# A change to a kernel

A Trainium2 kernel in Tile. Each change is traced through the code before it is run; then its result is given, and at the end why.

## The inputs

From the reference program:

~~~python
D_MODEL = 1024
BATCH = 1
SEQ = 4096
DEPTH = 1
D_MIX = D_MODEL
D_POOL = D_MIX // 4
POOL_WINDOWS = (2, 4, 8, 16)
N_POOL_GROUPS = len(POOL_WINDOWS)
POOL_GROUP = D_POOL // N_POOL_GROUPS
D_RWKV = D_MIX - D_POOL
HEAD_SIZE = 64
N_RWKV_HEADS = D_RWKV // HEAD_SIZE
D_DECAY_LORA = 64
D_AAA_LORA = 64
D_GATE_LORA = 128
D_RWKV_IN = 3 * D_RWKV + D_DECAY_LORA + D_AAA_LORA + D_GATE_LORA
D_IN = D_POOL + D_RWKV_IN
N_GROUPS = 4
EXPERTS_PER_GROUP = 8
N_EXPERTS = N_GROUPS * EXPERTS_PER_GROUP
TOP_K = 2
D_EXPERT = D_MODEL // 4
ROW_BLOCK = 128
LN_EPS = 1e-5
LNX_EPS = 64e-5
DEEPNORM_ALPHA = (2.0 * DEPTH) ** 0.25
DEEPNORM_BETA = (8.0 * DEPTH) ** -0.25
kernel_name = "hybrid_pool_rwkv7_hiermoe_deepnorm"
_drawn_inputs = setup_inputs
def setup_inputs(seed: int = 0) -> dict:
    key = jax.random.key(seed)
    ks = jax.random.split(key, 28)
    nrm = lambda k, shape, scale: jax.random.normal(k, shape, jnp.float32) * scale
    L = DEPTH
    return {
        "x": nrm(ks[0], (BATCH, SEQ, D_MODEL), 1.0),
        "w_in": nrm(ks[1], (L, D_MODEL, D_IN), D_MODEL ** -0.5),
        "pool_w": nrm(ks[2], (L, N_POOL_GROUPS, POOL_GROUP, POOL_GROUP), POOL_GROUP ** -0.5),
        "pool_scale": 1.0 + nrm(ks[3], (L, D_POOL), 0.1),
        "mu_shift": jax.random.uniform(ks[4], (L, D_RWKV_IN), jnp.float32),
        "w0": jnp.linspace(-6.0, -1.0, D_RWKV, dtype=jnp.float32)[None, :] + nrm(ks[5], (L, D_RWKV), 0.1),
        "w_up": nrm(ks[6], (L, D_DECAY_LORA, D_RWKV), 0.1),
        "a0": nrm(ks[7], (L, D_RWKV), 0.1),
        "a_up": nrm(ks[8], (L, D_AAA_LORA, D_RWKV), 0.1),
        "g_up": nrm(ks[9], (L, D_GATE_LORA, D_RWKV), D_GATE_LORA ** -0.5),
        "k_k": 0.85 + nrm(ks[10], (L, D_RWKV), 0.05),
        "k_a": 1.0 + nrm(ks[11], (L, D_RWKV), 0.05),
        "r_k": nrm(ks[12], (L, N_RWKV_HEADS, HEAD_SIZE), 0.1),
        "lnx_g": 1.0 + nrm(ks[13], (L, D_RWKV), 0.1),
        "lnx_b": nrm(ks[14], (L, D_RWKV), 0.01),
        "w_out": nrm(ks[15], (L, D_MIX, D_MODEL), D_MIX ** -0.5 * DEEPNORM_BETA),
        "ln1_g": 1.0 + nrm(ks[16], (L, D_MODEL), 0.05),
        "ln1_b": nrm(ks[17], (L, D_MODEL), 0.01),
        "router_group": nrm(ks[18], (L, D_MODEL, N_GROUPS), D_MODEL ** -0.5),
        "router_group_b": nrm(ks[19], (L, N_GROUPS), 0.01),
        "router_expert": nrm(ks[20], (L, D_MODEL, N_EXPERTS), D_MODEL ** -0.5),
        "router_expert_b": nrm(ks[21], (L, N_EXPERTS), 0.01),
        "exp_gate": nrm(ks[22], (L, N_EXPERTS, D_MODEL, D_EXPERT), D_MODEL ** -0.5),
        "exp_up": nrm(ks[23], (L, N_EXPERTS, D_MODEL, D_EXPERT), D_MODEL ** -0.5),
        "exp_down": nrm(ks[24], (L, N_EXPERTS, D_EXPERT, D_MODEL), D_EXPERT ** -0.5 * DEEPNORM_BETA),
        "ln2_g": 1.0 + nrm(ks[25], (L, D_MODEL), 0.05),
        "ln2_b": nrm(ks[26], (L, D_MODEL), 0.01),
    }
def setup_inputs(seed=0):
    import zlib
    import numpy as np
    out = dict(_drawn_inputs(seed))
    spreads = {}
    factors = {'w_up': 3.054,
     'a0': 4.183,
     'k_k': 20.528,
     'k_a': 3.122,
     'lnx_b': 8.0,
     'ln1_b': 3.724,
     'router_group_b': 21.635,
     'router_expert_b': 25.343,
     'ln2_b': 5.611}
    for name, (base, spread) in spreads.items():
        noise = np.random.default_rng([zlib.crc32(name.encode()), seed]).standard_normal(out[name].shape)
        drawn = base * np.exp(spread * noise) if base else spread * noise
        out[name] = __import__('jax').numpy.asarray(drawn.astype(out[name].dtype))
    for name, factor in factors.items():
        out[name] = (out[name] * factor).astype(out[name].dtype)
    return out
~~~

## The kernel

This version passes the check below. Parts that the changes do not touch are left out, as marked.

~~~python
import math
from contextlib import ExitStack
import concourse.bass as bass
from concourse import mybir
F32 = mybir.dt.float32
F32R = mybir.dt.float32r
I32 = mybir.dt.int32
AF = mybir.ActivationFunctionType
OP = mybir.AluOpType
PSUM = bass.MemoryType.PSUM
D = 1024
S = 4096
KD = D // 128
NPAIR = 6
SEG = 512
# ... lines 16 to 21 left out
def phase_project(tc, A, rkv, lora, mixT):
# ... lines 23 to 28 left out
    with ExitStack() as ctx:
        cst = ctx.enter_context(tc.tile_pool(name="pj_c", bufs=1))
        wst = ctx.enter_context(tc.tile_pool(name="pj_w", bufs=2))
        xp = ctx.enter_context(tc.tile_pool(name="pj_x", bufs=3))
        xtp = ctx.enter_context(tc.tile_pool(name="pj_xt", bufs=2))
        zp = ctx.enter_context(tc.tile_pool(name="pj_z", bufs=3))
        pacc = ctx.enter_context(tc.tile_pool(name="pj_acc", bufs=4, space=PSUM))
        ptr = ctx.enter_context(tc.tile_pool(name="pj_tr", bufs=3, space=PSUM))
        ident = cst.tile([128, 128], F32, name="pj_id")
        identity(nc, ident)
# ... lines 39 to 60 left out
        H = 16
# ... lines 62 to 69 left out
        wpool = ctx.enter_context(tc.tile_pool(name="pj_wr", bufs=1))
        for g in range(2):
# ... lines 72 to 74 left out
            def load_x(t):
                hi = xtp.tile([128, KD, SEG], F32R, name="xhi")
                lo = xtp.tile([128, KD, SEG], F32R, name="xlo")
                for q in range(QS):
                    xq = xp.tile([128, D], F32, name="xq")
                    nc.sync.dma_start(xq, x[t * SEG + q * 128:t * SEG + (q + 1) * 128, :])
                    qs = slice(q * 128, (q + 1) * 128)
                    for k0 in range(0, KD, 4):
                        pt = ptr.tile([128, 4, 128], F32, name="pt")
                        for k in range(4):
                            nc.tensor.transpose(pt[:, k, :], xq[:, (k0 + k) * 128:(k0 + k + 1) * 128], ident)
                        nc.scalar.activation(hi[:, k0:k0 + 4, qs], pt, AF.Copy)
                        nc.vector.tensor_tensor(lo[:, k0:k0 + 4, qs], pt, hi[:, k0:k0 + 4, qs].bitcast(F32),
                                                op=OP.subtract)
                xts[t] = (hi, lo)
            load_x(0)
            whi, wlo = [], []
            for i, (kind, c0, ix) in enumerate(ct):
# ... lines 93 to 100 left out
            for t in range(NT):
                if t + 1 < NT:
                    load_x(t + 1)
                xhi, xlo = xts.pop(t)
                later = {}
                for i, (kind, c0, ix) in enumerate(ct):
                    if i in later:
                        later.pop(i)()
# ... lines 109 to 113 left out
                    tok = slice(t * SEG, (t + 1) * SEG)
                    if kind == "p":
                        zb = zp.tile([128, H + SEG], F32, name="pzb", bufs=1)
                        nc.gpsimd.tensor_copy(zb[:, :H], pcar[:, ix, :])
                        nc.scalar.activation(zb[:, H:], ps, AF.Copy)
                        nc.gpsimd.tensor_copy(pcar[:, ix, :], zb[:, SEG:])
                        W = H + SEG
                        a = zp.tile([128, W], F32, name="pa", bufs=1)
                        b = zp.tile([128, W], F32, name="pb", bufs=1)
                        nc.vector.tensor_tensor(a[:, 1:], zb[:, 1:], zb[:, :W - 1], op=OP.add)
                        if ix == 0:
                            nc.vector.tensor_tensor(b[64:, 3:], a[64:, 3:], a[64:, 1:W - 2], op=OP.add)
                            nc.vector.tensor_copy(b[:64, 3:], a[:64, 3:])
                        else:
                            nc.vector.tensor_tensor(b[:, 3:], a[:, 3:], a[:, 1:W - 2], op=OP.add)
                            nc.vector.tensor_tensor(a[:, 7:], b[:, 7:], b[:, 3:W - 4], op=OP.add)
                            nc.vector.tensor_tensor(b[64:, 15:], a[64:, 15:], a[64:, 7:W - 8], op=OP.add)
# ... lines 131 to 138 left out
                        def mix(ix=ix, m=m, tok=tok):
                            pp = pacc.tile([128, SEG], F32, name="acc")
                            nc.tensor.matmul(pp, lhsT=pw[:, ix, :], rhs=m, start=True, stop=True)
                            po = zp.tile([128, SEG], F32, name="po", bufs=1)
                            nc.scalar.activation(po, pp, AF.Copy, scale=psc[:, ix:ix + 1])
                            nc.sync.dma_start(mixT[ix * 128:(ix + 1) * 128, tok], po)
# ... lines 145 to 148 left out
                    nc.scalar.activation(zm[:, 1:], ps, AF.Copy, scale=muc[:, ix:ix + 1])
# ... lines 150 to 156 left out
                        nc.scalar.activation(zo[:64], zo[:64], AF.Tanh)
                    else:
                        nc.scalar.activation(zo, zo, AF.Tanh, scale=0.5)
                        nc.vector.tensor_scalar(zo, zo, 0.5, 0.5, op0=OP.mult, op1=OP.add)
                    zh = zp.tile([128, 2, SEG], F32R, name="zh", bufs=1)
                    nc.scalar.activation(zh[:, 0, :], zo, AF.Copy)
                    nc.vector.tensor_tensor(zh[:, 1, :], zo, zh[:, 0, :].bitcast(F32), op=OP.subtract)
                    nc.sync.dma_start(lora[ix - 18][:, :, tok], zh.bitcast(F32))
TT = 256
NC = TT // 64
# ... lines 167 to 187 stand in the diff
        def load(n):
            t, g = divmod(n, 2)
            u = units[n] = {}
            tok = slice(t * TT, (t + 1) * TT)
            def get(j):
                x = u["rkv"[j]] = (un if j == 2 else ld).tile([128, 3, TT], F32, name="ld_" + "rkv"[j])
                nc.sync.dma_start(x, rkv[j][:, 3 * g:3 * g + 3, tok])
            get(0)
            get(1)
            if g == 0:
# ... lines 198 to 206 left out
        lo, up = slice(0, 64), slice(64, 128)
        rc, ac = (lo, up), (up, lo)
        def split(name, src):
# ... lines 210 to 215 left out
            nc.scalar.activation(h, w, AF.Copy)
            nc.vector.tensor_tensor(l, w, h.bitcast(F32), op=OP.subtract)
            if n == 64:
                nc.vector.memset(l[64:].bitcast(F32), 0.0)
            return h, l
        brief = ctx.enter_context(ExitStack())
        stg = brief.enter_context(tc.tile_pool(name="rw_w", bufs=1))
        first = load(0)
        for _ in first:
            pass
# ... lines 226 to 232 stand in the diff
        nc.vector.memset(ones2, 0.0)
        nc.vector.memset(avg, 0.0)
        for h, hs in enumerate((lo, up)):
            nc.vector.memset(ones[hs, hs], 1.0)
            nc.vector.memset(ones2[hs, h:h + 1], 1.0)
            nc.vector.memset(avg[hs, hs], 1.0 / 64)
        nc.vector.tensor_tensor(cen, ident, avg, op=OP.subtract)
        masks = []
        for j in range(2):
            mask = cst.tile([128, 128], F32, name=f"mask{j}")
            nc.gpsimd.memset(mask, 1.0)
            for hs in (lo, up):
                for cs, b in ((ac[j], -1), (rc[j], 0)):
                    nc.gpsimd.affine_select(out=mask[hs, cs], in_=mask[hs, cs], compare_op=OP.is_ge, fill=0.0, base=b,
                                            pattern=[[1, 64]], channel_multiplier=-1)
            masks.append(mask)
        smask = cst.tile([128, NC, 64], F32, name="smask")
# ... lines 250 to 263 left out
        rows = stg.tile([len(vecs) * NPAIR, 128], F32, name="rows")
        for i, m in enumerate(vecs):
            ap = A[m] if len(A[m].shape) == 2 else A[m].rearrange("l h d -> l (h d)")
            nc.sync.dma_start(rows[i * NPAIR:(i + 1) * NPAIR], ap.rearrange("l (c p) -> (l c) p", p=128))
        ps = ptr.tile([128, len(vecs), NPAIR], F32, name="tr")
        nc.tensor.transpose(ps.rearrange("p a b -> p (a b)"), rows, ident[:len(vecs) * NPAIR, :len(vecs) * NPAIR])
# ... lines 270 to 272 left out
        ka1 = cst.tile([128, NPAIR], F32, name="ka1")
        for x in (hw0, ha0, ka2):
            nc.vector.tensor_scalar(x, x, 0.5, None, op0=OP.mult)
        nc.vector.tensor_scalar(ka1, ka2, -1.0, 1.0, op0=OP.mult, op1=OP.add)
        P65 = cst.tile([128, CP, 65], F32, name="p65")
        nc.vector.memset(P65[:, :, 0:1], 1.0)
        def zeroed(name, shape, n):
            out = []
            for i in range(n):
                t = cst.tile(shape, F32, name=f"{name}{i}")
# ... lines 283 to 291 stand in the diff
        ch = ctx.enter_context(tc.tile_pool(name="rw_h", bufs=2))
        po = ctx.enter_context(tc.tile_pool(name="rw_o", bufs=1))
        def gate(t):
            lor[t][2] = ld.tile([128, 2, TT], F32R, name="lgt")
            nc.sync.dma_start(lor[t][2].bitcast(F32), lora[1][:, :, t * TT:(t + 1) * TT])
            yield
        flat = lambda x: x.rearrange("p a b -> p (a b)")
        ck = lambda x: flat(x).rearrange("p (c t) -> p c t", t=64)
        half = lambda x, j: x.rearrange("p (q j) t -> p q j t", j=2)[:, :, j]
        trio = lambda dt=F32: ptr.tile([128, 3, 128], dt, name="tr")
        duo = lambda: ptr.tile([128, 2, TT], F32, name="tr")
        def prep(n):
            t, g = divmod(n, 2)
            u = units[n]
            r, k = u["r"], u["k"]
            lw, la, _ = lor[t]
            thw = pr.tile([128, 3, TT], F32, name="thw")
            tha = pr.tile([128, 3, TT], F32, name="tha")
            kx = pr.tile([128, 3, TT], F32, name="kx")
            sq = pr.tile([128, 3, TT], F32, name="sq")
            for p in range(3):
                q = 3 * g + p
                qs = slice(q * 128, q * 128 + 128)
                ps = duo()
                for i, (w, x) in enumerate(((wup, lw), (aup, la))):
# ... lines 317 to 319 left out
                nc.scalar.activation(tha[:, p, :], ps[:, 1, :], AF.Tanh, bias=ha0[:, q:q + 1], scale=0.5)
                yield
            nc.scalar.activation(thw, thw, AF.Copy, bias=1.0)
            yield
            for p in range(3):
                q = 3 * g + p
                nc.scalar.activation(kx[:, p, :], k[:, p, :], AF.Copy, scale=kkc[:, q:q + 1])
            yield
            nc.scalar.activation(sq, kx, AF.Square)
            yield
            for p in range(3):
                nc.vector.tensor_tensor_scan(thw[:, p, :], flat(smask), thw[:, p, :], 0.0, op0=OP.mult, op1=OP.add)
            yield
            rt = po.tile([128, 3, TT], F32, name="ysq")[:2]
# ... lines 334 to 340 stand in the diff
            yield
            rn = pr.tile([96, 32], F32, name="rn", bufs=2)
            for f in range(2):
# ... lines 344 to 352 stand in the diff
            pc = u["pc"] = un.tile([128, CP], F32, name="pc", bufs=4)
            nc.scalar.activation(pc, P65[:, :, 64], AF.Copy)
            yield
            nc.scalar.activation(pin, ck(thw), AF.Exp, scale=CDEC)
            yield
            k2 = u["k2"] = thw
            for p in range(3):
                q = 3 * g + p
                nc.scalar.activation(k2[:, p, :], tha[:, p, :], AF.Identity, bias=ka1[:, q:q + 1], scale=ka2[:, q:q + 1])
            yield
            AR = u["AR"] = un.tile([128, CP, 128], F32, name="ar")
            for j in range(2):
                nc.vector.tensor_tensor(half(AR, j)[:, :, rc[j]], half(ck(r), j), half(P65, j)[:, :, 1:], op=OP.mult)
                yield
            for j in range(2):
                nc.vector.tensor_tensor(half(AR, j)[:, :, ac[j]], half(ck(kx), j), half(P65, j)[:, :, :64], op=OP.mult)
                yield
            nc.vector.scalar_tensor_tensor(tha, tha, 1.0, kx, op0=OP.add, op1=OP.mult)
            yield
# ... lines 372 to 394 stand in the diff
            g = n % 2
            u = units[n]
            r, v, k2 = u["r"], u["v"], u["k2"]
            for p in range(3):
                q = 3 * g + p
                nc.vector.scalar_tensor_tensor(k2[:, p, :], r[:, p, :], rkc[:, q:q + 1], k2[:, p, :],
                                               op0=OP.mult, op1=OP.mult)
            yield
            bv = u["bv"] = un.tile([128, 3, TT], F32, name="bv", bufs=4)
            for p0, m in ((0, 2), (2, 1)):
                ps = duo()
                for p in range(m):
                    nc.tensor.matmul(ps[:, p, :], lhsT=ones, rhs=k2[:, p0 + p, :], start=True, stop=True)
                nc.vector.tensor_tensor(bv[:, p0:p0 + m, :], ps[:, :m, :], v[:, p0:p0 + m, :], op=OP.mult)
                yield
        def invert(n, rn):
            e = nc.gpsimd
            G = pr.tile([96, 32, 32], F32, name="gi")
            for f in range(2):
                for b in range(2):
                    o = slice(b * 32, b * 32 + 32)
                    q = f * 48 + b * 24
                    nc.sync.dma_start(G[q:q + 24], gsc[n].rearrange("h i s t -> (h i) s t")[:, o, o])
            Dh = units[n]["D"] = pr.tile([96, 16, 32], F32, name="db", bufs=2)
            e.tensor_tensor(Dh, eye, rn.unsqueeze(1).to_broadcast([96, 16, 32]), op=OP.mult)
            e.tensor_tensor(G, G, rn.unsqueeze(1).to_broadcast([96, 32, 32]), op=OP.mult)
            tmp = pr.tile([96, 256], F32, name="tmp")
            for x in range(31):
                a, b = x // 2 + 1, 31 - x
                tm = tmp[:, :a * b].rearrange("p (a b) -> p a b", b=b)
                e.tensor_tensor(tm, Dh[:, :a, x:x + 1].to_broadcast([96, a, b]),
                                G[:, x, x + 1:].unsqueeze(1).to_broadcast([96, a, b]), op=OP.mult)
# ... lines 427 to 545 stand in the diff
            nc.scalar.activation(ysq, Y, AF.Square)
            yield
            nc.vector.tensor_reduce(ss, ysq, axis=mybir.AxisListType.X, op=OP.add)
            yield
            va = po.tile([128, NH], F32, name="va")
            yi = po.tile([128, NH], I32, name="yi")
            ra = po.tile([128, NH], F32, name="ra")
            tm = po.tile([128, NH], F32, name="tm")
            nc.vector.tensor_scalar(va, ss, 1.0 / 64, 64e-5, op0=OP.mult, op1=OP.add)
# ... lines 555 to 557 left out
            for _ in range(3):
# ... lines 559 to 563 left out
            nc.vector.tensor_tensor(Y, Y, ra.unsqueeze(2).to_broadcast([128, NH, 64]), op=OP.mult)
            yield
            yT = po.tile([128, 3, TT], F32, name="yT")
            for p in range(3):
                q = 3 * g + p
                ps = ptr.tile([128, TT], F32, name="tr")
                for c in range(NC // 2):
                    nc.tensor.transpose(ps[:, c * 128:c * 128 + 128], flat(Y[:, 6 * c + 2 * p:6 * c + 2 * p + 2, :]), ident)
# ... lines 572 to 575 left out
            for p0, m in ((0, 2), (2, 1)):
                ps = duo()
                for p in range(m):
                    q = 3 * g + p0 + p
                    for i, (a, b) in enumerate(((0, 0), (0, 1), (1, 0))):
                        nc.tensor.matmul(ps[:, p, :], lhsT=gup[a][:, q * 128:q * 128 + 128], rhs=lor[t][2][:, b, :],
                                         start=i == 0, stop=i == 2)
                nc.vector.tensor_tensor(yT[:, p0:p0 + m, :], yT[:, p0:p0 + m, :], ps[:, :m, :], op=OP.mult)
                if p0:
                    nc.sync.dma_start(mixT[256 + 384 * g:256 + 384 * g + 384, t * TT:(t + 1) * TT]
                                      .rearrange("(a p) t -> p a t", p=128), yT)
                    units.pop(n)
                yield
        pieces = []
# ... lines 590 to 600 stand in the diff
            if n:
                put(load(n), ST * (n - 3), LOAD)
            if n % 2 == 0:
                put(gate(n // 2), ST * (n + 1), GATE)
            put(prep(n), ST * (n - 2), PREP)
            put(bonus(n), ST * (n - 2), BONUS)
# ... lines 607 to 614 stand in the diff
NG = 4
EG = 8
CAP = 4096
PAD = 128
BPE = CAP // 128
LAG = 1
BATCHES = [4] * 7 + [3, 1]
GIVEN = [4] * 2 + [3] * 14 + [2] * 16
def bcast_row(ap, n):
    return bass.AP(tensor=ap.tensor, offset=ap.offset, ap=[[0, 128], [1, n]])
def phase_out(tc, A, mixT, hrow, acc, tab, firstd, pland):
    nc = tc.nc
    x = A["x"].rearrange("b s d -> (b s) d")
    with ExitStack() as ctx:
        wop = ctx.enter_context(tc.tile_pool(name="o_wo", bufs=1))
        cst = ctx.enter_context(tc.tile_pool(name="o_c", bufs=1))
        wst = ctx.enter_context(tc.tile_pool(name="o_w", bufs=2))
        mp = ctx.enter_context(tc.tile_pool(name="o_m", bufs=3))
        hp = ctx.enter_context(tc.tile_pool(name="o_h", bufs=3))
        sm = ctx.enter_context(tc.tile_pool(name="o_s", bufs=2))
        pacc = ctx.enter_context(tc.tile_pool(name="o_pa", bufs=4, space=PSUM))
        ptr = ctx.enter_context(tc.tile_pool(name="o_pt", bufs=2, space=PSUM))
        prt = ctx.enter_context(tc.tile_pool(name="o_pr", bufs=2, space=PSUM))
# ... lines 638 to 640 left out
        def load(q):
# ... lines 642 to 646 left out
            nc.scalar.activation(mh, m, AF.Copy)
# ... lines 648 to 654 left out
        for k in range(KD):
# ... lines 656 to 659 left out
            nc.scalar.activation(h, ws, AF.Copy)
# ... lines 661 to 663 left out
        ident = cst.tile([128, 128], F32, name="o_id")
        identity(nc, ident)
        before = cst.tile([128, 128], F32, name="before")
# ... lines 667 to 683 left out
        ii = cst.tile([128, NE], I32, name="ii")
        nc.gpsimd.iota(ii, pattern=[[1, NE]], base=0, channel_multiplier=0)
        iof = cst.tile([128, NE], F32, name="iof")
        nc.vector.tensor_copy(iof, ii)
# ... lines 688 to 703 left out
        def first(QB, eq, pos, n):
            t = sm.tile([128, QB, n], F32, name=f"first{n}")
            nc.vector.tensor_tensor(t, eq, iom[:, EG - n:].unsqueeze(1).to_broadcast([128, QB, n]), op=OP.mult)
            nc.vector.tensor_reduce(pos, t, axis=mybir.AxisListType.X, op=OP.min)
            nc.vector.tensor_scalar(pos, pos, float(n), None, op0=OP.add)
        def onehot(QB, out, pos, n):
            nc.vector.tensor_tensor(out, iof[:, :n].unsqueeze(1).to_broadcast([128, QB, n]),
                                    pos.unsqueeze(2).to_broadcast([128, QB, n]), op=OP.is_equal)
# ... lines 712 to 731 left out
        def plan():
# ... lines 733 to 735 left out
            sq = [128, NE, NE]
            nc.vector.tensor_tensor(gt, key.unsqueeze(1).to_broadcast(sq), key.unsqueeze(2).to_broadcast(sq), op=OP.is_gt)
# ... lines 738 to 782 left out
        def route(q0, QB, L):
            q1 = lambda t: t.unsqueeze(2)
# ... lines 785 to 789 left out
            gmb = q1(gm).to_broadcast([128, QB, NG])
# ... lines 791 to 800 left out
            nc.vector.tensor_tensor(el, L[:, :, NG:].rearrange("p q (g e) -> p q g e", e=EG),
                                    G1.unsqueeze(3).to_broadcast([128, QB, NG, EG]), op=OP.mult)
# ... lines 803 to 805 left out
            for s in range(2):
# ... lines 807 to 809 left out
                nc.vector.tensor_tensor(eq, es, q1(m).to_broadcast([128, QB, EG]), op=OP.is_equal)
# ... lines 811 to 819 left out
            W = sm.tile([128, QB, 2], F32, name="W")
# ... lines 821 to 825 left out
            nc.vector.reciprocal(W[:, :, 0], den)
            nc.vector.tensor_tensor(W[:, :, 1], W[:, :, 0], d, op=OP.mult)
            E = [sm.tile([128, QB, NE], F32, name=f"E{s}") for s in range(2)]
            for s in range(2):
                nc.vector.tensor_tensor(E[s].rearrange("p q (g e) -> p q g e", e=EG),
                                        G1.unsqueeze(3).to_broadcast([128, QB, NG, EG]),
                                        O[s].unsqueeze(2).to_broadcast([128, QB, NG, EG]), op=OP.mult)
            both = sm.tile([128, QB, NE], F32, name="both")
# ... lines 834 to 844 left out
            row = sm.tile([128, 2, QB, 2], I32, name="row")
            for s in range(2):
# ... lines 847 to 853 left out
                for q in range(QB):
                    nc.gpsimd.iota(row[:, s, q, 0:1], pattern=[[0, 1]], base=(q0 + q) * 128, channel_multiplier=1)
                nc.vector.tensor_copy(row[:, s, :, 1].bitcast(F32), W[:, :, s])
                for q in range(QB):
                    st = nc.gpsimd.indirect_dma_start(
                        out=tab, out_offset=bass.IndirectOffsetOnAxis(ap=ids[:, s, q, :], axis=0),
                        in_=row[:, s, q, :], in_offset=None)
                    for other in scat:
                        tc.declare_no_dep(st.ins, other.ins, reason="another place of the table")
                    scat.append(st)
            if q0 + QB == NQ - BATCHES[-1]:
# ... lines 865 to 867 left out
        def product(q, n):
            mh, ml, xt, h = state[q]
            ns = slice(n * 512, n * 512 + 512)
            ps = pacc.tile([128, 512], F32, name="o_ps")
            for k in range(KD):
                for i, (a, w) in enumerate(((mh, wh), (ml, wh), (mh, wl))):
# ... lines 874 to 876 left out
        def norm(q):
# ... lines 878 to 882 left out
            nc.scalar.activation(ah, h, AF.Copy, scale=ALPHA)
            nc.sync.dma_start(acc[t0:t0 + 128, :], ah)
        def turn(q):
            h = state[q][3]
            hT = hp.tile([128, KD, 128], F32, name="hT")
            for k0 in range(0, KD, 4):
                pt = ptr.tile([128, 4, 128], F32, name="o_pt")
                for k in range(4):
                    nc.tensor.transpose(pt[:, k, :], h[:, (k0 + k) * 128:(k0 + k + 1) * 128], ident)
                nc.scalar.activation(hT[:, k0:k0 + 4, :], pt, AF.Copy)
            state[q] = hT
        def logits(q):
            hT = state.pop(q)
            if q in begin:
                state["L"] = q, begin[q], sm.tile([128, begin[q], NG + NE], F32, name="L")
            q0, QB, L = state["L"]
# ... lines 899 to 901 left out
            nc.vector.tensor_tensor(L[:, q - q0, :], pl, br, op=OP.add)
            if q == q0 + QB - 1:
                state["route"] = route(q0, QB, L)
                next(state["route"])
        begin = {sum(BATCHES[:i]): n for i, n in enumerate(BATCHES)}
        for q in range(NQ + LAG + 1):
# ... lines 908 to 916 left out
            if 0 <= q - LAG - 1 < NQ:
                if q - LAG - 1 in begin and q > LAG + 1:
                    next(state["route"])
                logits(q - LAG - 1)
        next(state["route"])
        tc.no_sync_barrier()
        plan()
def ln_rows(nc, sm, h, leps, g, b):
    st = sm.tile([128, 2, 6], F32, name="ln_st")
    for n in range(2):
        nc.vector.bn_stats(st[:, n, :], h[:, n * 512:n * 512 + 512])
    mv = sm.tile([128, 2], F32, name="ln_mv")
    nc.vector.bn_aggr(mv, st)
    rs = sm.tile([128, 1], F32, name="ln_rs")
    nc.scalar.activation(rs, mv[:, 1:2], AF.Ln, bias=leps)
    nc.scalar.activation(rs, rs, AF.Exp, scale=-0.5)
    nc.vector.scalar_tensor_tensor(h, h, mv[:, 0:1], g, op0=OP.subtract, op1=OP.mult)
    nc.vector.scalar_tensor_tensor(h, h, rs, b, op0=OP.mult, op1=OP.add)
DE = 256
NF = DE // 128
def phase_moe(tc, A, hrow, acc, tab, firstd, pland):
# ... lines 938 to 944 left out
    with ExitStack() as ctx:
        cst = ctx.enter_context(tc.tile_pool(name="m_c", bufs=1))
        wst = ctx.enter_context(tc.tile_pool(name="m_ws", bufs=4))
        wsp = [ctx.enter_context(tc.tile_pool(name=f"m_w{i}", bufs=1)) for i in range(2)]
        xp = ctx.enter_context(tc.tile_pool(name="m_x", bufs=2))
        hp = ctx.enter_context(tc.tile_pool(name="m_h", bufs=2))
        pg = ctx.enter_context(tc.tile_pool(name="m_pg", bufs=3, space=PSUM))
        py = ctx.enter_context(tc.tile_pool(name="m_py", bufs=3, space=PSUM))
        ptr = ctx.enter_context(tc.tile_pool(name="m_pt", bufs=2, space=PSUM))
        ident = cst.tile([128, 128], F32, name="m_id")
        identity(nc, ident)
# ... lines 956 to 959 left out
        one = lambda ap: ap.rearrange("e p k f -> (e p) k f")
        shape = {"g": [128, KD, DE], "u": [128, KD, DE], "d": [128, NF, D]}
        def fetch(r, behind=()):
# ... lines 963 to 969 left out
            eng2.dma_start(ix[:, :GIVEN[r]], one(te[ds2, :, :GIVEN[r], :]))
            hi, lo = {}, {}
            for n, src in (("g", wg), ("u", wu), ("d", wd)):
                hi[n] = wsp[r % 2].tile(shape[n], F32R, name="wh_" + n)
                lo[n] = wsp[r % 2].tile(shape[n], F32R, name="wl_" + n)
                half = shape[n][1] // 2
                for s in (slice(0, half), slice(half, 2 * half)):
                    w = wst.tile([128, half, shape[n][2]], F32, name="ws")
                    eng.dma_start(w, one(src[ds, :, s, :]))
                    with ExitStack() as es:
                        for ins in behind:
                            es.enter_context(tc.issue_after(ins))
                        nc.scalar.activation(hi[n][:, s], w, AF.Copy)
                        nc.vector.tensor_tensor(lo[n][:, s], w, hi[n][:, s].bitcast(F32), op=OP.subtract)
            return ix, hi, lo
# ... lines 985 to 992 left out
        def turn(xg, store):
            for k0 in range(0, KD, 4):
                pt = ptr.tile([128, 4, 128], F32, name="m_pt")
                for k in range(4):
                    nc.tensor.transpose(pt[:, k, :], xg[:, (k0 + k) * 128:(k0 + k + 1) * 128], ident)
                store(slice(k0, k0 + 4), pt)
        last = []
        def rows(r, ix):
            xh = xp.tile([128, KD, KM * 128], F32R, name="xh", bufs=1)
            xl = xp.tile([128, KD, KM * 128], F32R, name="xl", bufs=1)
            for b in range(GIVEN[r]):
                bs = slice(b * 128, (b + 1) * 128)
                def store(ks, pt):
                    last[:] = [nc.scalar.activation(xh[:, ks, bs], pt, AF.Copy).ins,
                               nc.vector.tensor_tensor(xl[:, ks, bs], pt, xh[:, ks, bs].bitcast(F32),
                                                       op=OP.subtract).ins]
                turn(gather(ix[:, b]), store)
            return xh, xl
        def hidden(r, hi, lo, xh, xl):
            N = 128 * GIVEN[r]
            out = []
            for f in range(NF):
                fs = slice(f * 128, (f + 1) * 128)
                ps = []
                for n in "gu":
                    p = pg.tile([128, 512], F32, name="p_gu")
                    for k in range(KD):
                        for i, (a, c) in enumerate(((hi[n], xh), (hi[n], xl), (lo[n], xh))):
# ... lines 1021 to 1028 left out
                nc.scalar.activation(a[:, :N], sg[:, :N], AF.Copy)
# ... lines 1030 to 1032 left out
        def weigh(ps, ix):
            y = hp.tile([128, D], F32, name="y")
            for n, p in enumerate(ps):
                nc.scalar.activation(y[:, n * 512:n * 512 + 512], p, AF.Copy, scale=ix[:, 1:2].bitcast(F32))
            scatter(ix, y)
        def down(r, ix, hi, lo, hid):
            ps = {}
            def part(j, f):
                b, n = divmod(j, 2)
# ... lines 1042 to 1044 left out
                for i, (x, w) in enumerate(((a, hi), (c, hi), (a, lo))):
# ... lines 1046 to 1057 left out
        x = rows(0, cur[0])
        for r in range(NE):
            ix, hi, lo = cur
            if r + 1 < NE:
                cur = fetch(r + 1, list(last))
            hid = hidden(r, hi, lo, *x)
            if r + 1 < NE:
                x = rows(r + 1, cur[0])
            down(r, ix, hi, lo, hid)
        n = nc.values_load(orow[0:1, 0, 2:3], min_val=0, max_val=128)
        with tc.For_i(0, n) as i:
# ... lines 1069 to 1073 left out
            for m, src in (("g", wg), ("u", wu), ("d", wd)):
                w[m] = wsp[0].tile(shape[m], F32R, name="wh_" + m).bitcast(F32)
                eng.dma_start(w[m], one(src[bass.ds(er, 1)]))
            xT = xp.tile([128, KD, KM * 128], F32R, name="xh", bufs=1).bitcast(F32)
            turn(gather(ix), lambda ks, pt: nc.scalar.activation(xT[:, ks, :128], pt, AF.Copy))
            hid = hp.tile([128, KM * 128], F32, name="sg")
            for f in range(NF):
                fs = slice(f * 128, (f + 1) * 128)
# ... lines 1082 to 1099 left out
def phase_final(tc, A, acc, out):
    nc = tc.nc
    o = out.rearrange("b s d -> (b s) d")
    with ExitStack() as ctx:
        cst = ctx.enter_context(tc.tile_pool(name="f_c", bufs=1))
        hp = ctx.enter_context(tc.tile_pool(name="f_h", bufs=24))
        sm = ctx.enter_context(tc.tile_pool(name="f_s", bufs=3))
# ... lines 1107 to 1113 left out
        for n in GROUPS:
            st = sm.tile([128, n, 2, 6], F32, name="f_st")
            mv = sm.tile([128, n, 2], F32, name="f_mv")
            rs = sm.tile([128, n], F32, name="f_rs")
            mr = sm.tile([128, n], F32, name="f_mr")
            hs = []
            for i in range(n):
                h = hp.tile([128, D], F32, name="f_h")
                nc.sync.dma_start(h, acc[(t + i) * 128:(t + i + 1) * 128, :])
                for c in range(2):
                    nc.vector.bn_stats(st[:, i, c, :], h[:, c * 512:c * 512 + 512])
                nc.vector.bn_aggr(mv[:, i, :], st[:, i])
                hs.append(h)
            nc.scalar.activation(rs, mv[:, :, 1], AF.Ln, bias=leps)
            nc.scalar.activation(rs, rs, AF.Exp, scale=-0.5)
            nc.vector.scalar_tensor_tensor(mr, mv[:, :, 0], -1.0, rs, op0=OP.mult, op1=OP.mult)
            for i, h in enumerate(hs):
                nc.scalar.activation(h, h, AF.Identity, bias=mr[:, i:i + 1], scale=rs[:, i:i + 1])
# ... lines 1132 to 1135 left out
def body(tc, A, out):
    with tc.tile_pool(name="dram", bufs=1, space=bass.MemoryType.DRAM) as dp:
# ... lines 1138 to 1140 left out
        gsc = dp.tile([NU, 2, CP, 64, 64], F32, name="d_gsc")
        dsc = dp.tile([NU, 2 * 2 * CP, 32, 32], F32, name="d_dsc")
# ... lines 1143 to 1149 left out
        phase_rwkv(tc, A, rkv, lora, mixT, gsc, dsc, rsc)
# ... lines 1151 to 1173 left out
~~~

## The check

Each version is built for the chip and then run in the instruction-level simulator with its race detector on. The run must end, and the outputs must be finite and agree with the reference within bounds. A version can fail by a data race, a semaphore race, a deadlock, NaN or inf, wrong values, a read of memory that it has not written, or a refusal by the build. The simulator fills memory that was never written with NaN and refuses most reads of bytes that still belong to an earlier tile. Tile gives a tile its slot at its first write; tiles of one tag take their slots in the order in which the code first writes them, while other ready work may be reordered; a deadlock over slots is found when the kernel is built.

## Change 1, to the kernel above

~~~diff
--- before.py
+++ after.py
@@ -167,21 +167,22 @@
 NU = 2 * (S // TT)
 CP = 3 * NC
 ST = 24 * NC
-LOAD = [12.75, 81.25]
-GATE = [-59.5]
-PREP = [-71.75, -71.0, -70.25, -68.0, -66.5, -66.5, -56.75, -55.25, -55.25, -55.25, -46.25, -31.0, -21.0, -21.0, -21.0, -8.75, -8.75, -8.75, -6.0, 1.25, 1.25, 1.25, 1.25, 20.25, 21.0, 21.0, 21.0, 21.0, 21.0, 21.0, 21.25, 30.75]
-BONUS = [6.0, 22.75, 23.25]
-MERGE = [40.75, 87.0, 106.75, 106.75, 117.5, 117.5]
-POST = [28.75, 35.0, 35.0, 37.25, 57.75, 76.0, 86.0, 113.25, 113.25, 115.5, 118.25, 152.5, 155.75]
-AHEAD = [4.5, 9.0]
-CHUNK = [11.5, 26.25, 30.5, 31.75, 40.25]
+LOAD = [2, 81]
+GATE = [-59]
+PREP = [-71, -70, -69, -66, -64, -60, -57, -54, -53, -52, -45, -44, -40, -36, -23, -21, -18, -15, -12, -10, -6, -4, -2, -1, 0, 4, 12, 28, 36, 38]
+BONUS = [2, 18, 19]
+MERGE = [52, 70, 74, 74, 84, 84]
+POST = [4, 12, 13, 20, 24, 28, 36, 49, 50, 51, 60, 66, 67]
+TAIL = [-4]
+VALUES = [-27]
+CHUNK = [0, 8, 16]
 def phase_rwkv(tc, A, rkv, lora, mixT, gsc, dsc, rsc):
     nc = tc.nc
     with ExitStack() as ctx:
         cst = ctx.enter_context(tc.tile_pool(name="rw_c", bufs=1))
         ld = ctx.enter_context(tc.tile_pool(name="rw_l", bufs=2))
         un = ctx.enter_context(tc.tile_pool(name="rw_u", bufs=3))
-        ptr = ctx.enter_context(tc.tile_pool(name="rw_pt", bufs=4, space=PSUM))
+        ptr = ctx.enter_context(tc.tile_pool(name="rw_pt", bufs=3, space=PSUM))
         pch = ctx.enter_context(tc.tile_pool(name="rw_pc", bufs=1, space=PSUM))
         units = {}
         lor = {}
@@ -226,7 +227,7 @@
         ident = cst.tile([128, 128], F32, name="rw_id")
         identity(nc, ident)
         ones = cst.tile([128, 128], F32, name="ones")
-        ones2 = cst.tile([128, 2], F32, name="ones2")
+        ones2 = cst.tile([128, 128], F32, name="ones2")
         cen = cst.tile([128, 128], F32, name="cen")
         avg = cst.tile([128, 128], F32, name="avg")
         nc.vector.memset(ones, 0.0)
@@ -283,9 +284,9 @@
                 (nc.gpsimd if len(out) % 2 else nc.vector).memset(t, 0.0)
                 out.append(t)
             return out
-        Us = zeroed("ut", [128, 2, CP, 64], 2)
-        RSs = [cst.tile([128, 6, 64], F32, name=f"rs{i}") for i in range(3)]
-        Ss = [zeroed(f"st{g_}", [128, 3, 128], 2) for g_ in range(2)]
+        Us = zeroed("ut", [128, 2, CP // 2, 64], 2)
+        RSs = [cst.tile([128, 2, 2, 3, 64], F32, name=f"rs{i}") for i in range(3)]
+        Ss = [zeroed(f"st{g_}", [128, 3, 64], 2) for g_ in range(2)]
         brief.close()
         ctx.enter_context(tc.manual_schedule())
         pr = ctx.enter_context(tc.tile_pool(name="rw_p", bufs=1))
@@ -334,7 +335,7 @@
             for p0, m in ((0, 2), (2, 1)):
                 ps = duo()
                 for p in range(m):
-                    nc.tensor.matmul(ps[:2, p, :], lhsT=ones2, rhs=sq[:, p0 + p, :], start=True, stop=True)
+                    nc.tensor.matmul(ps[:, p, :], lhsT=ones2, rhs=sq[:, p0 + p, :], start=True, stop=True)
                 nc.scalar.activation(rt[:, p0:p0 + m, :], ps[:2, :m, :], AF.Copy)
                 yield
             nc.sync.dma_start(rsc[n], rt)
@@ -344,9 +345,6 @@
                 for b in range(2):
                     q = f * 48 + b * 24
                     nc.sync.dma_start(rn[q:q + 24], rsc[n].rearrange("h p (c b x) -> b (h p c) x", b=2, x=32)[b])
-            yield
-            nc.vector.tensor_scalar(rn, rn, 1e-24, None, op0=OP.max)
-            nc.vector.reciprocal(rn, rn)
             yield
             pin = ck(sq)
             nc.scalar.activation(P65[:, :, 1:], ck(thw), AF.Exp, scale=-CDEC)
@@ -372,23 +370,29 @@
             nc.vector.tensor_tensor(k2, k2, k, op=OP.mult)
             yield
             KB = u["KB"] = un.tile([128, CP, 128], F32, name="kb")
-            nc.vector.tensor_tensor(KB[:, :, lo], ck(k2), pin, op=OP.mult)
-            yield
-            nc.vector.scalar_tensor_tensor(KB[:, :, up], ck(tha), -0.5, pin, op0=OP.mult, op1=OP.mult)
+            for j in range(2):
+                nc.vector.tensor_tensor(half(KB, j)[:, :, rc[j]], half(ck(k2), j), half(pin, j), op=OP.mult)
+                yield
+            for j in range(2):
+                nc.vector.tensor_tensor(half(KB, j)[:, :, ac[j]], half(ck(tha), j), half(pin, j), op=OP.mult)
+                yield
+            nc.vector.tensor_scalar(rn, rn, 1e-24, -2.0, op0=OP.max, op1=OP.mult)
+            nc.vector.reciprocal(rn, rn)
             yield
             G = u["G"] = un.tile([128, 2, CP, 128], F32, name="g")
             for c in range(NC):
-                for h, hs in enumerate((lo, up)):
-                    ps = trio()
-                    for p in range(3):
-                        i = p * NC + c
-                        nc.tensor.matmul(ps[:, p, :], lhsT=KB[hs, i, :], rhs=AR[hs, i, :], start=True, stop=True)
-                    nc.vector.tensor_tensor(G[:, h, c::NC, :], ps, masks[c % 2].unsqueeze(1).to_broadcast([128, 3, 128]),
-                                            op=OP.mult)
-                    yield
+                ps = [trio(), trio()]
+                for p in range(3):
+                    i = p * NC + c
+                    for h, hs in enumerate((lo, up)):
+                        nc.tensor.matmul(ps[h][:, p, :], lhsT=KB[hs, i, :], rhs=AR[hs, i, :], start=True, stop=True)
+                for h in range(2):
+                    nc.vector.tensor_tensor(G[:, h, c::NC, :], ps[h],
+                                            masks[c % 2].unsqueeze(1).to_broadcast([128, 3, 128]), op=OP.mult)
+                yield
             gd = gsc[n].rearrange("h (q j) s t -> j s (h q) t", j=2)
             for j in range(2):
-                nc.sync.dma_start(gd[j], G[up].rearrange("p h (q j) t -> p j (h q) t", j=2)[:, j, :, ac[j]])
+                nc.sync.dma_start(gd[j], G[ac[j]].rearrange("p h (q j) t -> p j (h q) t", j=2)[:, j, :, ac[j]])
             invert(n, rn)
             yield
         def bonus(n):
@@ -427,119 +431,127 @@
                 e.tensor_tensor(Dh[:, :a, x + 1:], Dh[:, :a, x + 1:], tm, op=OP.add)
         def merge(n):
             u = units[n]
-            U = Us[n % 2]
+            U = u["U"] = Us[n % 2]
             Dh = u["D"]
             for f in range(2):
                 nc.sync.dma_start(dsc[n, :, f::2, :], Dh[f * 48:f * 48 + 48])
             Uf = U.rearrange("p h i y -> p (h i) y")
-            dv = dsc[n].rearrange("(b q) x y -> b x q y", b=2)
-            for b in range(2):
-                q = 64 + 32 * b
-                nc.sync.dma_start(Uf[q:q + 32, :, 32 * b:32 * b + 32], dv[b])
-            yield
-            W = ch.tile([128, 2, CP, 32], F32, name="w", bufs=1)
-            nc.vector.transpose(W[64:96], U[64:96, :, :, :32])
-            yield
-            ps = ptr.tile([128, CP, 32], F32, name="tr")
-            for i in range(CP):
-                if i == CP // 2:
-                    yield
-                a = ac[i % 2].start
-                for h in range(2):
-                    nc.tensor.matmul(ps[64 * h + 32:64 * h + 64, i, :], lhsT=u["G"][64:96, h, i, a + 32:a + 64],
-                                     rhs=W[64:96, h, i, :], start=True, stop=True)
-            for h in range(2):
-                nc.scalar.activation(W[96:, h], ps[64 * h + 32:64 * h + 64], AF.Copy)
-            yield
-            ps = ptr.tile([128, CP, 32], F32, name="tr")
-            for i in range(CP):
-                if i == CP // 2:
-                    yield
-                for h in range(2):
-                    nc.tensor.matmul(ps[64 * h:64 * h + 32, i, :], lhsT=W[96:, h, i, :], rhs=U[96:, h, i, 32:],
-                                     start=True, stop=True)
-            for h in range(2):
-                nc.vector.tensor_copy(U[64:96, h, :, 32:], ps[64 * h:64 * h + 32])
-            u["U"] = U
-            yield
+            dv = dsc[n].rearrange("(b q j) x y -> b j x q y", b=2, j=2)
+            for j in range(2):
+                for b in range(2):
+                    q = ac[j].start + 32 * b
+                    nc.sync.dma_start(Uf[q:q + 32, :, 32 * b:32 * b + 32], dv[b, j])
+            yield
+            W = ch.tile([128, CP, 32], F32, name="w", bufs=1)
+            nc.vector.transpose(W[:96], Uf[:96, :, :32])
+            yield
+            G = u["G"].rearrange("p h (q j) t -> p j (h q) t", j=2)
+            quarter = [(slice(a.start, a.start + 32), slice(a.start + 32, a.start + 64)) for a in ac]
+            for s in range(2):
+                ps = [ptr.tile([128, CP, 32], F32, name="tr") for _ in range(2)]
+                for q in range(CP):
+                    if q == CP // 2:
+                        yield
+                    for j in range(2):
+                        q0, q1 = quarter[j]
+                        if s == 0:
+                            nc.tensor.matmul(ps[j][q1, q, :], lhsT=G[q0, j, q, q1], rhs=W[q0, q, :],
+                                             start=True, stop=True)
+                        else:
+                            nc.tensor.matmul(ps[j][q0, q, :], lhsT=W[q1, q, :], rhs=Uf[q1, q, 32:],
+                                             start=True, stop=True)
+                for j in range(2):
+                    q0, q1 = quarter[j]
+                    if s == 0:
+                        nc.scalar.activation(W[q1], ps[j][q1], AF.Copy)
+                    else:
+                        nc.vector.tensor_copy(Uf[q0, :, 32:], ps[j][q0])
+                yield
         NM = NU * NC
-        PH = [(p, h) for p in range(3) for h in range(2)]
+        HP = [(h, p) for p in range(3) for h in range(2)]
         ops = {m: {} for m in range(NM + 2)}
         cur = [0, 0]
-        def ahead(m):
+        PA = pch.tile([128, 2, 512], F32, name="pza")
+        PR = pch.tile([128, 2, 512], F32, name="pzr")
+        three = lambda x: x.rearrange("p h (a i) -> p h a i", i=64)
+        pza, pzu, pzr = three(PA[:, :, :192]), three(PA[:, :, 192:384]), three(PR[:, :, :192])
+        def tail(m):
             n, c = divmod(m, NC)
             u = units[n]
-            o = ops[m]
-            ii = [p * NC + c for p in range(3)]
-            T = o["T"] = ch.tile([128, 3, 128], F32, name="kbT")
+            T = ops[m]["T"] = ch.tile([128, 3, 128], F32, name="kbT")
             ps = trio()
             for p in range(3):
-                nc.tensor.transpose(ps[:, p, :], u["KB"][:, ii[p], :], ident)
+                nc.tensor.transpose(ps[:, p, :], u["KB"][:, p * NC + c, :], ident)
             nc.scalar.activation(T, ps, AF.Copy)
             yield
-            pz = o["pz"] = pch.tile([128, 6, 64], F32, name="pz", bufs=2)
-            for q, (p, h) in enumerate(PH):
-                for cs in ((ac[c % 2], rc[c % 2]) if q == 0 else (ac[c % 2],)):
-                    nc.tensor.matmul(pz[cs, q, :], lhsT=u["G"][lo, h, ii[p], cs], rhs=o["R"][lo, q, :],
-                                     start=q == 0, stop=False, skip_group_check=True)
-            yield
-        def values(m):
+        def values(k):
+            n, c = divmod(2 * k, NC)
+            v = units[n]["v"]
+            R = RSs[k % 3]
+            ps = trio()
+            for p in range(3):
+                nc.tensor.matmul(ps[:, p, :], lhsT=v[:, p, c * 64:c * 64 + 128], rhs=cen, start=True, stop=True)
+            for j in range(2):
+                ops[2 * k + j]["R"] = R[:, j]
+                nc.scalar.activation(R[rc[j], j], ps[rc[j]].rearrange("p a (h i) -> p h a i", i=64), AF.Copy)
+            yield
+        def fromk(m, q):
+            if m >= NM:
+                return
             n, c = divmod(m, NC)
-            v = units[n]["v"]
-            R = ops[m]["R"] = RSs[m % 3]
-            ps = trio()
-            def one(p):
-                nc.tensor.matmul(ps[lo, p, :], lhsT=v[:, p, c * 64:c * 64 + 64], rhs=cen, start=True, stop=True)
-            def store():
-                nc.scalar.activation(R[lo], ps[lo].rearrange("p a (h i) -> p (a h) i", i=64), AF.Copy)
-            return one, store
+            h, p = HP[q]
+            j = c % 2
+            nc.tensor.matmul(pza[ac[j], h, p, :], lhsT=units[n]["G"][rc[j], h, p * NC + c, ac[j]],
+                             rhs=ops[m]["R"][rc[j], h, p, :], start=q < 2, stop=False, skip_group_check=True)
         def chunk(m):
             n, c = divmod(m, NC)
             g, j = n % 2, c % 2
             u = units[n]
-            o = ops.pop(m)
-            ii = [p * NC + c for p in range(3)]
-            pz, R, G = o["pz"], o["R"], u["G"]
+            o = ops[m]
+            R, G, AR = o["R"], u["G"], u["AR"]
             St = Ss[g][cur[g]]
             Sn = Ss[g][1 - cur[g]]
             cur[g] = 1 - cur[g]
-            for p in range(3):
-                nc.tensor.matmul(pz[:, 2 * p:2 * p + 2, :], lhsT=u["AR"][:, ii[p], :], rhs=St[:, p, :], start=False,
-                                 stop=False, skip_group_check=True)
-            Z = ch.tile([128, 6, 64], F32, name="z")
-            nc.scalar.activation(Z[up], pz[ac[j]], AF.Copy)
-            yield
-            pa = pch.tile([128, 6, 64], F32, name="pa")
-            one, store = values(m + 2) if m + 2 < NM else (lambda p: None, lambda: None)
-            for q, (p, h) in enumerate(PH):
-                nc.tensor.matmul(pa[up, q, :], lhsT=u["U"][up, h, ii[p], :], rhs=Z[up, q, :], start=True, stop=True)
-                if h:
-                    one(p)
-            nc.scalar.activation(R[up], pa[up], AF.Copy)
-            yield
-            store()
+            if m == 0:
+                for q in range(6):
+                    fromk(0, q)
+            hs = (lo, up)
+            for h, p in HP:
+                h = 1 - h
+                nc.tensor.matmul(pza[ac[j], h, p, :], lhsT=AR[hs[h], p * NC + c, ac[j]], rhs=St[hs[h], p, :],
+                                 start=False, stop=True, skip_group_check=True)
+            Z = ch.tile([128, 2, 3, 64], F32, name="z")
+            nc.scalar.activation(Z[ac[j]], pza[ac[j]], AF.Copy)
+            for h, p in HP:
+                h = 1 - h
+                nc.tensor.matmul(pzr[rc[j], h, p, :], lhsT=AR[hs[h], p * NC + c, rc[j]], rhs=St[hs[h], p, :],
+                                 start=p == 0, stop=False, skip_group_check=True)
+            yield
+            for q, (h, p) in enumerate(HP):
+                nc.tensor.matmul(pzu[ac[j], h, p, :], lhsT=u["U"][ac[j], h, p * (NC // 2) + c // 2, :],
+                                 rhs=Z[ac[j], h, p, :], start=True, stop=True, skip_group_check=True)
+                fromk(m + 1, q)
+            nc.scalar.activation(R[ac[j]], pzu[ac[j]], AF.Copy)
             yield
             pn = pch.tile([128, 3, 64], F32, name="pn")
-            for q, (p, h) in enumerate(PH):
-                hs = slice(64 * h, 64 * h + 64)
-                nc.tensor.matmul(pn[hs, p, :], lhsT=o["T"][:, p, hs], rhs=R[:, q, :], start=True, stop=True)
+            for h, p in HP:
+                nc.tensor.matmul(pn[hs[h], p, :], lhsT=o["T"][:, p, hs[h]], rhs=R[:, h, p, :], start=True, stop=True)
             pcb = u["pc"][:, c::NC].unsqueeze(2).to_broadcast([128, 3, 64])
-            for hs in (lo, up):
-                nc.vector.tensor_tensor(Sn[hs, :, hs], pn[hs], St[hs, :, hs], op=OP.add)
-                nc.vector.tensor_tensor(Sn[hs, :, hs], Sn[hs, :, hs], pcb[hs], op=OP.mult)
-            yield
-            for q, (p, h) in enumerate(PH):
-                rows = slice(0 if q else 64, 128)
-                nc.tensor.matmul(pz[rc[j], q, :], lhsT=G[rows, h, ii[p], rc[j]], rhs=R[rows, q, :], start=False,
-                                 stop=q == 5, skip_group_check=True)
+            nc.vector.tensor_tensor(Sn, pn, St, op=OP.add)
+            nc.vector.tensor_tensor(Sn, Sn, pcb, op=OP.mult)
+            for h, p in HP:
+                nc.tensor.matmul(pzr[rc[j], h, p, :], lhsT=G[:, h, p * NC + c, rc[j]], rhs=R[:, h, p, :],
+                                 start=False, stop=True, skip_group_check=True)
             if c == 0:
-                u["Y"] = po.tile([128, NC // 2, 6, 64], F32, name="y", bufs=2)
-            nc.scalar.activation(u["Y"][rc[j], c // 2], pz[rc[j]], AF.Copy)
+                u["Y"] = po.tile([128, NC // 2, 3, 2, 64], F32, name="y", bufs=2)
+            if j:
+                nc.scalar.activation(u["Y"][:, c // 2].rearrange("p a h i -> p h a i"), pzr, AF.Copy)
+            ops.pop(m)
             yield
         def post(n):
             t, g = divmod(n, 2)
             u = units[n]
-            Y = u["Y"].rearrange("p c a i -> p (c a) i")
+            Y = u["Y"].rearrange("p c a h i -> p (c a h) i")
             NH = NC * 3
             ysq = po.tile([128, 3, TT], F32, name="ysq").rearrange("p a (b i) -> p (a b) i", i=64)
             ss = po.tile([128, NH], F32, name="ss")
@@ -590,11 +602,7 @@
         def put(gen, base, places):
             pieces.extend((base + x, gen) for x in places)
         def begin():
-            for m in range(2):
-                one, store = values(m)
-                for p in range(3):
-                    one(p)
-                store()
+            next(values(0))
             yield
         put(begin(), 0, [-1])
         for n in range(NU):
@@ -607,8 +615,10 @@
             put(merge(n), ST * (n - 1), MERGE)
             put(post(n), ST * (n + 1), POST)
             for m in range(n * NC, n * NC + NC):
-                put(ahead(m), ST // NC * m, AHEAD if m else [-0.5, -0.5])
+                put(tail(m), ST // NC * m, TAIL)
                 put(chunk(m), ST // NC * m, CHUNK)
+                if m % 2 == 0 and m:
+                    put(values(m // 2), ST // NC * m, VALUES)
         for _, gen in sorted(pieces, key=lambda x: x[0]):
             next(gen)
 NE = 32
~~~

### Trace

1. The hunks, in order.
- Placement lists retuned; `AHEAD` removed, `TAIL` and `VALUES` added.
- `rw_pt` (PSUM, tag `tr`) goes from 4 to 3 slots.
- `ones2` widens to [128,128]; its matmul writes `ps[:, p, :]`.
- `Us` [128,2,6,64], `RSs` [128,2,2,3,64], `Ss` [128,3,64].
- The `rn` clamp moves later and gains a factor -2; the -0.5 leaves `KB`; `KB` halves alternate by parity j.
- G matmuls use two live `trio()` tiles; `gd` reads `G[ac[j]]`.
- `merge` is rewritten per parity, with `W` [128,12,32].
- `PA`, `PR` are new persistent PSUM tiles; `tail`, `values`, `fromk`, `chunk` are rewritten.
- `Y` is reshaped; `begin` and the put loop change.

2. Do the place lists match the yields? The old `PREP` has 32 entries. The change removes 1 (clamp), adds 2 (KB goes from 2 to 4), adds 1 (new clamp) and removes 4 (G goes from 8 to 4): 31. The new list: -71,-70,-69,-66,-64,-60,-57,-54,-53,-52 (10), -45,-44,-40,-36,-23,-21,-18,-15,-12,-10 (20), -6,-4,-2,-1,0,4,12,28,36,38 (30). That is 30 against 31, so the yields need a direct count.

3. Direct count of the new `prep`: 3 (p loop), thw 4, kx 5, sq 6, scan 7, ones2 two trips 9, after `rsc` 10, after the `rn` loads 11, pc 12, pin 13, k2 14, AR 16, 18, tha 19, k2·k 20, KB 22, 24, clamp 25, G 29, invert 30. One more yield may stand between the `P65` Exp and `pc`, in the two lines the diff does not print.

4. The old count settles it. Before the change there are two yields around the clamp where one remains: the removed block is `yield`, clamp, reciprocal, and the trailing `yield` stays. Old, without the hidden yield: 11, clamp 12, pc 13, pin 14, k2 15, AR 19, tha 20, k2·k 21, KB 23, G 31, invert 32. That equals 32, so no hidden yield exists. New from old: -1 (clamp), +2 (KB), +1 (clamp), -4 (G) = -2, giving 30. Step 2's sum was wrong; 30 matches. `merge`: 1+1+2×2 = 6, matches. `chunk` 3, `tail` 1, `values` 1.

5. PSUM banks. `tr` 3 × 2 KiB; `PA` and `PR` are 2×512×4 = 4 KiB, 2 banks each; `pn` 768 B, 1 bank. Total 3+2+2+1 = 8, exactly full. Index h selects the bank in `PA` and `PR`.

6. Slots of `tr`. In `merge`, two tiles stay live across `if q == CP // 2: yield`, leaving one slot. Piece 2 at 70 opens both, piece 3 at 74 closes them; piece 4 at 74 opens, piece 5 at 84 closes. Base is 96(n-1). Does a piece needing two slots fall inside? The G pieces of `prep(n')` are entries 26 to 29: 4, 12, 28, 36 on base 96(n'-2), so modulo 96 they lie outside 70 to 84. Inside the window: `prep` at -23,-21,-18,-15,-12 (entries 15 to 19, vector work only), `values` at 24m-27 for even m, which is 21 or 69 modulo 96, before 70; `tail` at 68 and 92; `post` ends at 67; `bonus` ends at 19. Nothing takes `tr` inside the window, so no cycle.

7. Row tiles. The G matmuls for h=0, 1 (rows lo, up) go to separate tiles; `merge` uses `ps[j]` per row range. In `chunk`, the AR matmuls with rows `hs[h]` write bank h. `fromk(m)` uses rows `rc[j]` into bank h, quadrants `ac[j]`; the later AR matmul uses rows `hs[h]` into the same bank and quadrants. Do they overlap? `fromk(m+1)` is followed by `pn` and `pzr` full-row matmuls, and the AR matmul waits on `Sn`, which depends on `pn`. The Trainium skill, TensorE: Matmul & The Clock Gate, states matmuls finish in program order, so `fromk` is done. At m=0, j=0, `fromk(0)` uses rows lo directly before the AR matmul with h=1, rows up, bank 1, quadrants up. The last `fromk` (q=5) is h=1, bank 1, rows lo. Both write bank 1, quadrants `ac[0]`=up, from different row tiles, with only queue order between them.

8. The Trainium skill, PSUM — Partial Sum Buffer, says different row tiles may not access one bank at once and software must synchronise them. `St` at m=0 is the memset tile, long done, so no wait separates the two writes. The steady state has a related case: `pzu[ac[j]]` uses rows `ac[j]`, and `fromk(m+1)` uses rows `rc[j']` = `ac[j]`, the same row tile; that closes. `pza` then `pzr` AR matmuls: `PR` bank h always rows `hs[h]`. The `pzu` matmuls, rows `ac[j]`, wait on `Z`, which waits on the `pza` writes. The `pzr` G matmuls are full-row and wait on `R`. Only m=0 stays exposed; the passing code ordered `rows` specially for q=0, which indicates this rule is live.

9. Written-bits. `fromk` with `start=q < 2` clears bank 0 and 1 in quadrants `ac[j']`; `pzu` starts clear quadrants `ac[j]`, the other half, after `pza[ac[j]]` has `stop=True` and is read. `pzr` starts at p==0 per bank. Consistent.

10. First reads. `W[:96]` covers q0 = 64:96 and 0:32; `W[q1]` is written before s=1. `values(k)` at 48k-27 writes `R[rc[j], j]` before `fromk(2k)` at 48k-16. `R[ac[j]]` is written before `pn`. `RSs` rotates over 3 with one pair ahead. `pzr` is copied at j=1 once both halves are written; the next `pzr` write follows that copy. `ones2` is fully memset.

11. Values. `KB` columns `rc[j]` hold k, so G rows `rc[j]` pair with v rows of R, and `T` matches. The masks use `hs` slices for both halves, so rows swap safely. `rn` = 1/(-2·max) scales `Dh` and `G` by -0.5, replacing the factor taken out of `KB`: R's a-rows carry -0.5, and G's b-rows carry it in `invert`. `merge`: D1·G·D2 holds two factors with unscaled G, equal to the old product times -0.5. `dsc` order (b h p c) splits into q=(h,p,c//2), j, matching `p * (NC // 2) + c // 2`. `W[96:]` as lhsT at row 96 stood before.

12. Weighing. Counts, banks, slots, bits and values close. One access stays open: at m=0 `fromk(0,5)` (rows lo) and the first AR matmul (rows up) write `PA` bank 1, upper quadrants, back to back with no wait. It occurs in the first chunk on every schedule. The forecast is a PSUM bank conflict, with a pass possible if a wait lands between them.

Verdict before the run: it fails with a data race (chance of passing: 40 in 100).

### Result

The version failed with a data race.

~~~text
PsumBankConflict: PSUM bank conflict (core 0): PE WRITE(pza_7389) and the earlier PE WRITE(pza_7389) both use PSUM bank 4, partitions 64-95, and nothing orders them: the earlier instruction is PE instruction #4912 and engine PE is only synchronized with PE instructions through #4906. PSUM collision: two Tensor Engine matmuls from different row tiles (stationary operands at SBUF partitions 0 and 64, tiling mode 64x64) write the same PSUM bank quadrant (partitions 64-127 and 64-127) without ordering. The PE array runs different row tiles of one tiling mode concurrently; on trn2 this is NRT error 1004 (PSUM_COLLISION) at 4 or more fp32 columns per matmul and silently wrong sums at 1-2 columns.
Prior Instruction I-7942 :  PE Matmult out=[dt.float32@pza_7389_set+66176:[[1024, 64], [1, 64]]] in=[dt.float32@rs0_7366_set+320:[[768, 64], [1, 64]], dt.float32@g_7466_set+2624:[[3072, 64], [1, 64]]] start_tensor_calc=False stop_tensor_calc=False tile_size=(64, 64) tile_position=(0, 64) 
Current Instruction I-7943 :  PE Matmult out=[dt.float32@pza_7389_set+66048:[[1024, 64], [1, 64]]] in=[dt.float32@st00_7369_set+12288:[[192, 64], [1, 64]], dt.float32@ar_7445_set+98368:[[1536, 64], [1, 64]]] start_tensor_calc=False stop_tensor_calc=True tile_size=(64, 64) tile_position=(64, 64) 
~~~

## Trying a fix

Steps 7 and 8 found it: I-7942 is `fromk(0, 5)`, `rs0` rows 0-63; I-7943 is the first AR matmul, `st00` rows 64-127. Both write `pza` bank 4. A repair must drop one writer or wait; `St` is zero at m=0, so its AR product can go.

~~~diff
--- before.py
+++ after.py
@@ -517,5 +517,5 @@
                     fromk(0, q)
             hs = (lo, up)
-            for h, p in HP:
+            for h, p in HP if m else []:
                 h = 1 - h
                 nc.tensor.matmul(pza[ac[j], h, p, :], lhsT=AR[hs[h], p * NC + c, ac[j]], rhs=St[hs[h], p, :],
@@ -529,7 +529,10 @@
             yield
             for q, (h, p) in enumerate(HP):
+                if q == 5:
+                    fromk(m + 1, 5)
                 nc.tensor.matmul(pzu[ac[j], h, p, :], lhsT=u["U"][ac[j], h, p * (NC // 2) + c // 2, :],
                                  rhs=Z[ac[j], h, p, :], start=True, stop=True, skip_group_check=True)
-                fromk(m + 1, q)
+                if q < 5:
+                    fromk(m + 1, q)
             nc.scalar.activation(R[ac[j]], pzu[ac[j]], AF.Copy)
             yield
~~~

At m=0 `Z` now copies only `fromk` sums, which is the same value, and `pzu` waits for `Z`. At a unit's first chunk `St` is its own parity's older state, not the one that the previous chunk wrote; the `R` copy, which reads both banks of `PA`, and hence `pn`, follow `fromk(m + 1, 5)`. Bits stay in separate quadrants. The open group at m=0 resembles the old `stop=False` read. Later, unreached chunks could still hide a conflict or a wrong value. Chance of passing: 80 in 100.

The patched version passed the check.

The run confirms that the pair at m=0 was the fault. The patch cures it: the needless zero product goes, and `pzu` waits through `Z`. It was not run on a chip. "A repair must drop one writer or wait" is too strict: the passing kernel used a full-row `AR` matmul. No run tested the reorder of `fromk(m + 1, 5)` alone; it holds the last `pzu` behind that matmul.

## Why change 1 failed

The rule comes from the Trainium skill, PSUM — Partial Sum Buffer: different row tiles must not write one bank at the same time, and software must order them. At 64 columns per matmul a chip would be harmed too, with error 1004. The kernel before the change was safe here because its `AR` matmul used all 128 rows, `u["AR"][:, ii[p], :]`, not a second 64-row tile.

The trace in hindsight. Step 7 decided it, naming the message's exact pair. Five steps hold a false statement:
- Step 2, "31": 32-1+2+1-4 = 30; step 4 corrected it.
- Step 3, "the two lines the diff does not print": lines 344 to 352 of the kernel all stand in the diff, and `pc` follows them directly, so no line is hidden there.
- Step 6, "Piece 2 at 70 opens both": the piece at 70 only runs the transpose into `W`. The two tiles are opened and closed by the two pieces at 74, and again by the two at 84, so the windows are shorter than the trace says and its conclusion stands.
- Step 7, "waits on `Sn`, which depends on `pn`": false at c=0, where the previous chunk wrote the other g's state; at m=4 `St` is the zeroed `Ss[1][0]`. The order there likely comes from `pn` waiting on the `R` copy. The patched version keeps the `AR` matmuls at m=4 and passed, but with `fromk(m + 1, 5)` moved before the last `pzu`.
- Step 8, "ordered `rows` specially for q=0, which indicates this rule is live": that slice skips the `lo` rows `ahead` already added at q=0.

Step 6's "Nothing takes `tr`" rested partly on left-out lines of `load`. The first result settles that no wait lands between the pair. No second fault showed.

To carry over. When a full-row matmul is split into row tiles that share a PSUM bank and quadrant, check each pair of writes from different row tiles, adjacent or not, for something that orders them. Check the first trip separately, where an operand from a memset is already ready and supplies no wait.
